# A change to a kernel

A Trainium2 kernel in raw Bass. Each change is traced through the code before it is run; then its result is given, and at the end why.

## The inputs

From the reference program:

~~~python
D_MODEL = 1024
BATCH = 1
SEQ = 256
DEPTH = 2
GRID_W = 64
CTX_LEN = 256
HEAD_DIM = 64
ATTN_DIM = D_MODEL // 2
N_Q_HEADS = ATTN_DIM // HEAD_DIM
N_KV_HEADS = N_Q_HEADS // 4
Q_PER_KV = N_Q_HEADS // N_KV_HEADS
KV_DIM = N_KV_HEADS * HEAD_DIM
GMLP_DIM = D_MODEL - ATTN_DIM
GMLP_GROUP_DIM = 128
N_GMLP_GROUPS = GMLP_DIM // GMLP_GROUP_DIM
CHUNK = 128
MIX_DIM = ATTN_DIM + GMLP_DIM
IN_DIM = ATTN_DIM + 2 * KV_DIM + 2 * GMLP_DIM
FF_DIM = 4 * D_MODEL
Q_BLOCK = 128
ROPE_THETA = 10000.0
EPS = 1e-6
N_MOD = 6
N_DIFF_HEADS = 4
DIFF_V_DIM = 2 * HEAD_DIM
DIFF_QK = N_DIFF_HEADS * 2 * HEAD_DIM
DIFF_WIDTH = N_DIFF_HEADS * DIFF_V_DIM
N_FOX_HEADS = 8
FOX_WIDTH = N_FOX_HEADS * HEAD_DIM
N_BUCKETS = 32
MAX_DISTANCE = 128
N_KEYS = 128
N_EXPERTS = N_KEYS * N_KEYS
PEER_HEADS = 8
PEER_TOPK = 16
PEER_QDIM = 256
PEER_HALF = PEER_QDIM // 2
TOKEN_BLOCK = 128
IN_SIZES = (DIFF_QK, DIFF_QK, DIFF_WIDTH, FOX_WIDTH, FOX_WIDTH, FOX_WIDTH, N_FOX_HEADS, D_MODEL, D_MODEL)
def setup_inputs(seed=0):
    out = dict(first_inputs(seed))
    for name, value in second_inputs(seed + 1).items():
        if name != "x":
            out[name + "_2"] = value
    return out
def setup_inputs(seed=0):
    import zlib
    import numpy as np
    out = dict(_drawn_inputs(seed))
    spreads = {}
    factors = {'norm1_g': 4.072,
     'q_norm_g': 8.0,
     'k_norm_g': 8.0,
     'gmlp_norm_g': 6.82,
     'b_spatial': 6.988,
     'norm2_g': 2.834,
     'norm1_g_2': 7.261,
     'b_forget_2': 8.0,
     'diff_lambda_2': 8.0,
     'diff_subln_g_2': 52.488,
     'norm2_g_2': 59.383,
     'final_norm_g_2': 8.412}
    for name, (base, spread) in spreads.items():
        noise = np.random.default_rng([zlib.crc32(name.encode()), seed]).standard_normal(out[name].shape)
        drawn = base * np.exp(spread * noise) if base else spread * noise
        out[name] = __import__('jax').numpy.asarray(drawn.astype(out[name].dtype))
    for name, factor in factors.items():
        out[name] = (out[name] * factor).astype(out[name].dtype)
    return out
~~~

## The kernel

This version passes the check below. Parts that the changes do not touch are left out, as marked.

~~~python
import math
from contextlib import ExitStack
import numpy as np
import concourse.bass as bass
from concourse import mybir
F32 = mybir.dt.float32
U32 = mybir.dt.uint32
ALU = mybir.AluOpType
ACT = mybir.ActivationFunctionType
AX = mybir.AxisListType
P = 128
D = 1024
KD = D // P
LAYERS = 2
LAT = 2
TILES = 4
SEQ = LAT * P
HD = 64
AH, AKV = 8, 2
QW, KVW, GW = 512, 128, 512
ZW = QW + 2 * KVW
FF = 4 * D
EPS = 1e-6
CH = 512
SLOTS = 4
SCALE = HD ** -0.5
DH, FH = 4, 8
W2IN = 5128
FFCOL = 3072
PH, TOPK, NK = 8, 16, 128
NE = NK * NK
VECTORS, CONSTS = 7, 9
CHUNKS_A, CHUNKS_B = 68, 18
PICKS = PH * TOPK
ROWS = 16
HALF = ROWS // 2
NEG = -1.0e30
REL = 384
def t5_bucket(dist, buckets=32, far=128):
    n = np.maximum(dist, 0)
    exact = buckets // 2
    nf = np.maximum(n, 1).astype(np.float32)
    large = exact + (np.log(nf / np.float32(exact)) / np.float32(math.log(far / exact))
                     * np.float32(buckets - exact)).astype(np.int32)
    return np.where(n < exact, n, np.minimum(large, buckets - 1))
# ... lines 46 to 70 left out
def build(nc, A, out):
    ctx = ExitStack()
    with ctx:
        ctx.enter_context(nc.allow_non_contiguous_dma("small strided loads"))
        def sb(name, shape, dt=F32):
            return ctx.enter_context(nc.sbuf_tensor(name, shape, dt))
        def sem(name):
            return ctx.enter_context(nc.semaphore(name))
        def spread(ap, axis, n):
            ap = ap.unsqueeze(axis)
            shape = list(ap.shape)
            shape[axis] = n
            return ap.broadcast_to(shape)
        ring = sb("ring", [P, SLOTS, KD * CH])
        x = sb("x", [P, TILES, D])
        hT = sb("hT", [P, KD, TILES * P])
        big = sb("big", [P, 16384])
# ... lines 88 to 110 left out
        layerE = sb("layerE", [P, 1])
        gcol = sb("gcol", [P, KD])
        iota = sb("iota", [P, 16])
        rel = sb("rel", [33, DH])
        bfc = sb("bfc", [FH, 1])
        picks = sb("picks", [P, LAT, PICKS], U32)
        gates = sb("gates", [P, LAT, PICKS])
        dots = sb("dots", [P, LAT, PICKS])
        d16 = sb("d16", [P, ROWS])
        pick_now = sb("pick_now", [P, 2, HALF], U32)
        bias_rows = nc.dram_tensor("bias_rows", [DH, P, REL], F32).ap()
# ... lines 122 to 147 left out
        yT = hT[:, 4:8, :].rearrange("p a (b t) -> p (a b) t", b=2)
        mT = xn[:, :, :].rearrange("p a (b t) -> p (a b) t", b=4)
        qq = big[:, 0:4096].rearrange("p (a t) -> p a t", a=2 * PH)
        sc = big[:, 4096:8192].rearrange("p (t a n) -> p t a n", t=LAT, a=2 * PH)
        w1 = big[:, 8192:10240]
        w2 = big[:, 10240:12288]
        tv = big[:, 14336:14592].rearrange("p (a n) -> p a n", n=16)
        tif = big[:, 14592:14848].rearrange("p (a n) -> p a n", n=16)
        bv = big[:, 14848:14976].rearrange("p (a n) -> p a n", n=16)
        bf = big[:, 14976:15232].rearrange("p (c a n) -> p c a n", c=2, n=16)
        ei = big[:, 15232:15488].rearrange("p (c n) -> p c n", c=2)
        ti = big[:, 15488:15744].bitcast(U32).rearrange("p (a n) -> p a n", n=16)
        bp = big[:, 15744:15872].bitcast(U32).rearrange("p (a n) -> p a n", n=16)
        bi = big[:, 15872:16128].bitcast(U32).rearrange("p (c a n) -> p c a n", c=2, n=16)
        expert = big[:, :].rearrange("p (s n) -> p s n", s=ROWS)
        diag = hT[:, 0:3, :].rearrange("p a (b n) -> p (a b) n", n=P)
        junk = [xn[:, 0, :], hT[:, 6:8, :].rearrange("p a n -> p (a n)")]
        acc = xn[:, 1, :]
        ttok = gate[:, 0, :, :]
        bias = gate[:, 1, 0, :].rearrange("p (h n) -> p h n", h=DH)
# ... lines 168 to 175 left out
        bank = [ctx.enter_context(nc.psum_tensor(f"bank{i}", [P, 512], F32)) for i in range(8)]
        FIRST = ["col", "rel", "mod", "modT", "gate", "xTv", "xTs", "z", "ws", "qkT", "sp", "s",
                 "pT", "o", "mT", "y", "f1", "f2"]
        SECOND = {"BxTv": 4, "BxTs": 4, "proj": 36, "ff": 1, "sk": 1, "Bs": 32, "BpT": 24, "Bo": 4,
                  "yT": 4, "mg": 8, "By": 4, "q2": 16, "sc": 8, "acc": 2}
        filled = {f: sem("filled_" + f) for f in FIRST + list(SECOND)}
        emptied = {f: sem("emptied_" + f) for f in FIRST + list(SECOND)}
        landed = [sem(f"chunk_landed{i}") for i in range(SLOTS)]
        chunk_used = sem("chunk_used")
        vectors_in, consts_in, x_in, bmod_in, wide_in = sem("vectors_in"), sem("consts_in"), sem("x_in"), sem("bmod_in"), sem("wide_in")
        bias_out, bias_in, final_in = sem("bias_out"), sem("bias_in"), sem("final_in")
        cond_zero, modA_ready = sem("cond_zero"), sem("modA_ready")
        xn_ready, qn_ready, vn_ready = sem("xn_ready"), sem("qn_ready"), sem("vn_ready")
        nm_ready, pv_done, mix_ready = sem("nm_ready"), sem("pv_done"), sem("mix_ready")
        layer_done = sem("layer_done")
        result_ready, out_done = sem("result_ready"), sem("out_done")
        row_in = [sem(f"row_in{i}") for i in range(ROWS)]
        VROWS = [j for j in range(ROWS) if j % 4 == 3]
        PROWS = [j for j in range(ROWS) if j % 4 != 3]
        NV, NP, RUN = len(VROWS), len(PROWS), PICKS // ROWS
        PER = {"Bxn": 4, "ff_z": 1, "ff_e": 1, "c_ready": 1, "p_ready": 32, "w_ready": 8,
# ... lines 197 to 201 left out
        S = {f: sem(f) for f in PER}
# ... lines 203 to 206 left out
            def __init__(self):
                self.layer, self.n, self.held = None, {}, [None] * 8
            def at(self, n, name):
                return n if self.layer is None else self.layer * PER[name] + n
            def next(self, fam):
                self.n[fam] = self.n.get(fam, 0) + 1
                return self.at(self.n[fam], fam)
            def freed(self, b):
                if self.held[b] is None:
                    return (consts_in, 16 * CONSTS) if self.layer is None else (layer_done, self.layer + 1)
                old, n = self.held[b]
                return emptied[old], self.at(n, old)
            def claim(self, fam, b):
                self.n[fam] = self.n.get(fam, 0) + 1
                self.held[b] = (fam, self.n[fam])
                return bank[b]
            def new_layer(self, layer):
                self.layer, self.n, self.held = layer, {}, [None] * 8
# ... lines 225 to 230 left out
        GROUP_OF = [g for g, (kind, *_) in enumerate(GROUPS) for _ in range(2 - kind)]
        LAST_GROUP = [3, 7, 15, 23]
        BETWEEN = [("ff", 0, 0)] + [("cols", c, i) for c in (3, 4) for i in range(4)]
        BETWEEN += [("rows", 5, t) for t in range(LAT)] + [("cols", c, i) for c in range(6, 10) for i in range(4)]
        assert len(BETWEEN) == len(GROUPS) + 3
        COLUMN = {0: 0, 1: 1, 3: 2, 4: 3}
        SHIFTS = [[(kind, half) for kind in COLUMN for half in range(2) if (2 * kind + half) % 4 == g] for g in range(4)]
        @block.sync
        def _(sp):
            count = 0
            def put(src, slot):
                k, w = src.shape[1], src.shape[2]
                dst = ring[:, slot, 0:k * w].rearrange("p (k n) -> p k n", k=k)
                sp.dma_start(dst, src).then_inc(landed[slot], 16)
            def chunk(src):
                nonlocal count
                if count >= SLOTS:
                    sp.wait_ge(chunk_used, count - SLOTS + 1)
                put(src, count % SLOTS)
                count += 1
            def mod_chunk(layer, c):
                chunk(A["w_mod"][layer].rearrange("(k p) n -> p k n", p=P)[:, :, c * CH:(c + 1) * CH])
# ... lines 253 to 273 left out
            with sp.Fori(0, LAYERS) as l:
                c = 0
                def chunk_of_layer(src):
                    nonlocal c
                    sp.wait_ge(chunk_used, l * CHUNKS_B + CHUNKS_A + max(0, c - SLOTS + 1))
                    sp.nop(nofuse=True)
                    put(src, c % SLOTS)
                    c += 1
                def of_layer(name):
                    w = A[name].rearrange("l (k p) n -> l p k n", p=P)
                    return w[bass.ds(l, 1)].rearrange("l p k n -> (l p) k n")
                w = of_layer("w_in_2")
                for a in (0, 512, 1024, 1536, 2048, 2560, 3080, 3592, 4104, 4616):
# ... lines 287 to 293 left out
                assert c == CHUNKS_B
            sp.wait_ge(result_ready, 1)
            sp.dma_start(out.rearrange("o (t p) n -> (o p) t n", p=P), xn[:, :, :]).then_inc(out_done, 16)
            sp.wait_ge(out_done, 16)
        @block.gpsimd
        def _(pool):
            me = Side()
            def load(dst, src, s):
                pool.dma_start(dst, src).then_inc(s, 16)
            load(onehot, A["onehot"], consts_in)
            load(rel[0:32, :], A["rel_bias_2"], consts_in)
# ... lines 305 to 309 left out
            for layer in range(LAYERS):
                if layer:
                    pool.wait_ge(emptied["sp"], me.at(TILES, "sp"))
                for c in range(12):
                    q = 32 * (c % 4)
                    load(bmod[c // 4][q:q + 2, :], A["b_mod"][layer:layer + 1, c * CH:(c + 1) * CH].broadcast_to([2, CH]),
                         bmod_in)
                pool.wait_ge(emptied["mod"], me.at(12 * (layer + 1), "mod"))
                for a in range(AH + AKV):
                    g = A["q_norm_g" if a < AH else "k_norm_g"][layer:layer + 1]
# ... lines 320 to 322 left out
                if layer == 0:
                    pool.wait_ge(emptied["rel"], 1)
                    load(bias_rows, spread(brow, 1, P), bias_out)
            pool.wait_ge(bias_out, 16)
            pool.wait_ge(layer_done, 1)
            load(bias, bass.AP(tensor=bias_rows.tensor, offset=P - 1, ap=[[REL - 1, P], [P * REL, DH], [1, SEQ]]), bias_in)
            load(mask, A["mask"], bias_in)
            pool.sem_inc(S["free_v"], ROWS)
            pool.sem_inc(S["free_p"], NP)
            with pool.Fori(0, LAYERS) as l:
                me.new_layer(l)
                pool.wait_ge(layer_done, me.at(1, "layer_done"))
                def of_layer(name):
                    return A[name][bass.ds(l, 1)]
# ... lines 337 to 342 left out
                load(subln, of_layer("diff_subln_g_2").broadcast_to([P, P]), S["small_in"])
                load(sk, A["sub_keys_2"].rearrange("l a n d -> l n a d")[bass.ds(l, 1)]
                     .rearrange("l n a d -> (l n) a d"), S["small_in"])
                load(wide[:, :], of_layer("norm2_g_2").broadcast_to([P, D]), S["gain_in"])
                pool.wait_ge(S["picked"], me.at(LAT, "picked"))
                for t in range(LAT):
                    for v, name in enumerate(("expert_u_2", "expert_v_2")):
                        table = A[name].rearrange("l e n -> (l e) n")
                        base_v = t * (PICKS + NV * RUN) + v * PICKS
                        base_p = t * NP * RUN
                        if v:
                            pool.wait_ge(S["free_v"], me.at(ROWS + base_v - HALF, "free_v"))
                        elif t:
                            pool.wait_ge(S["free_v"], me.at(ROWS + base_v - NV // 2, "free_v"))
                            pool.wait_ge(S["free_p"], me.at(NP + base_p - NP // 2, "free_p"))
                        pool.nop(nofuse=True)
                        with pool.Fori(0, RUN) as i:
                            for half in range(2):
                                rate = NV if v else ROWS
                                pool.wait_ge(S["free_v"], me.at(i * rate + ROWS + base_v - rate + rate // 2 * (half + 1), "free_v"))
                                if v:
                                    pool.wait_ge(S["free_p"], me.at(i * NP + base_p + NP // 2 * (half + 1), "free_p"))
                                elif half:
                                    pool.wait_ge(S["free_p"], me.at(NP + base_p, "free_p"))
                                pool.tensor_copy(pick_now[:, half, :],
                                                 picks[:, t, bass.ds(i * ROWS + half * HALF, HALF)]
                                                 ).then_inc(S["picks_now"], 1)
                                pool.wait_ge(S["picks_now"], me.at(i * 2 + (2 * t + v) * 2 * RUN + half + 1, "picks_now"))
                                pool.nop(nofuse=True)
                                for j in range(HALF):
                                    s = half * HALF + j
                                    pool.indirect_dma_start(
                                        out=expert[:, s, :], out_offset=None, in_=table,
                                        in_offset=bass.IndirectOffsetOnAxis(ap=pick_now[:, half, j:j + 1], axis=0),
                                    ).then_inc(row_in[s], 16)
            pool.wait_ge(layer_done, 1 + LAYERS)
            load(wide[:, :], A["final_norm_g_2"].rearrange("(o n) -> o n", o=1).broadcast_to([P, D]), final_in)
        @block.tensor
        def _(pe):
            me = Side()
            chunks = 0
            def next_chunk():
                nonlocal chunks
                slot, n = chunks % SLOTS, chunks // SLOTS + 1
                if me.layer is None:
                    pe.wait_ge(landed[slot], 16 * n)
                else:
                    before = len(range(slot, CHUNKS_A, SLOTS))
                    pe.wait_ge(landed[slot], me.at(16 * (n + before), f"landed{slot}"))
                chunks += 1
                return slot
            def fill(fam, ins):
                ins.then_inc(filled[fam], 1)
            read = 0
            def used(m=1):
                nonlocal read
                read += m
            def tell(ins):
                nonlocal read
                if read:
                    ins.then_inc(chunk_used, read)
                    read = 0
            def norm_T(fams, source, ready, tiles, name=None, first=0):
                for t in range(tiles):
                    pe.wait_ge(ready, me.at(first + t + 1, name))
                    for half, fam in enumerate(fams):
                        pe.wait_ge(*me.freed((2 * t + half) % 8))
                        o = me.claim(fam, (2 * t + half) % 8)
                        for b in range(4):
                            k = 4 * half + b
                            last = nc.tensor.transpose(o[:, b * P:(b + 1) * P], source(t)[:, k * P:(k + 1) * P], eye[:, :])
                            if b == 0:
                                tell(last)
                        fill(fam, last)
            def product(o, lhs, rhs):
                n = len(lhs)
                last = None
                for k in range(n):
                    last = nc.tensor.matmul(o, lhs[k], rhs[k], start=k == 0, stop=k == n - 1)
                    if k == 0 and n == KD:
                        tell(last)
                return last
# ... lines 425 to 447 left out
            for layer in range(LAYERS):
                NT = TILES if layer == 0 else LAT
# ... lines 450 to 520 left out
                N = NT * AH
# ... lines 522 to 608 left out
            with pe.Fori(0, LAYERS) as l:
# ... lines 610 to 616 left out
                def columns(fam, b, slot, block):
                    pe.wait_ge(*me.freed(b % 8))
                    o = me.claim(fam, b % 8)
                    fill(fam, product(o[:, 0:SEQ],
                                      [ring[:, slot, k * CH + block * P:k * CH + (block + 1) * P] for k in range(KD)],
                                      [h2[:, k, :] for k in range(KD)]))
                def tokens(b, slot, t):
                    pe.wait_ge(*me.freed(b % 8))
                    o = me.claim("proj", b % 8)
                    fill("proj", product(o[:, :], [h2[:, k, t * P:(t + 1) * P] for k in range(KD)],
                                         [ring[:, slot, k * CH:(k + 1) * CH] for k in range(KD)]))
# ... lines 628 to 757 left out
                for t in range(LAT):
                    outs = [bank[2 * t], bank[2 * t + 1]]
                    if t == 0:
                        pe.wait_ge(emptied["sc"], me.at(8, "sc"))
                    for half in range(2):
                        nc.tensor.matmul(outs[half][:, :], eye[:, :], x[:, t, half * CH:(half + 1) * CH],
                                         start=True, stop=False, skip_group_check=True)
                    with pe.Fori(0, RUN) as i:
                        for n, j in enumerate(PROWS):
                            pe.wait_ge(row_in[j], me.at(i * 16 + (2 * t + 1) * RUN * 16 + 16, "row_in"))
                            pe.wait_ge(S["diag_ready"], me.at(i * NP + t * NP * RUN + n + 1, "diag_ready"))
                            for half in range(2):
                                last = nc.tensor.matmul(outs[half][:, :], diag[:, n, :],
# ... lines 771 to 779 left out
        def _(act):
            me = Side()
            def free(fam, ins):
                ins.then_inc(emptied[fam], 1)
            def load(dst, src, s):
                act.dma_start(dst, src).then_inc(s, 16)
# ... lines 786 to 800 left out
            for layer in range(LAYERS):
                NT = TILES if layer == 0 else LAT
# ... lines 803 to 810 left out
                def norm_evac(which, tiles):
                    act.wait_ge(modA_ready, layer + 1)
                    for t in range(tiles):
                        act.wait_ge(filled["xTs"], me.next("xTs"))
                        for i in range(4):
                            k = 4 + i
                            last = nc.scalar.activation(hT[:, k, t * P:(t + 1) * P],
                                                        bank[(2 * t + 1) % 8][:, i * P:(i + 1) * P], ACT.Identity,
                                                        bias=modcol[:, 2 * which, k, t // 2:t // 2 + 1],
                                                        scale=modA[:, which, k, t // 2:t // 2 + 1])
                        free("xTs", last)
# ... lines 822 to 850 left out
                N = NT * AH
# ... lines 852 to 875 left out
            with act.Fori(0, LAYERS) as l:
# ... lines 877 to 884 left out
                def projected(c, i, b):
                    act.wait_ge(filled["proj"], me.next("proj"))
                    if c >= 6:
                        ins = nc.scalar.activation(sig[:, c // 8, c % 2 * 4 + i, :], bank[b][:, 0:SEQ], ACT.Sigmoid)
                    elif c % 3 == 2:
                        ins = nc.scalar.activation(dfv[:, c // 3, i, :], bank[b][:, :], ACT.Copy)
                    else:
                        ins = nc.scalar.activation(dfT[:, c // 3 * 2 + c % 3, i, :], bank[b][:, 0:SEQ], ACT.Copy,
                                                   scale=SCALE if c % 3 == 0 else 1.0)
                    free("proj", ins)
# ... lines 895 to 940 left out
                for c in range(5):
# ... lines 942 to 945 left out
                    if c >= 1:
                        for t in range(LAT):
                            act.wait_ge(filled["sc"], me.next("sc"))
                            b = 4 * (c % 2) + t if c < 4 else 4 + t
                            free("sc", nc.scalar.activation(sc[:, t, 4 * c - 4:4 * c, :],
                                                            bank[b][:, :].rearrange("p (a n) -> p a n", a=4), ACT.Copy))
                for t in range(LAT):
                    act.wait_ge(S["gate_z"], me.at(t + 1, "gate_z"))
                    nc.scalar.activation(gates[:, t, :], gates[:, t, :], ACT.Exp).then_inc(S["gate_e"], 1)
                for t in range(LAT):
                    act.wait_ge(S["dotted"], me.at(t + 1, "dotted"))
                    nc.scalar.activation(dots[:, t, :], dots[:, t, :], ACT.Gelu).then_inc(S["acted"], 1)
                    act.wait_ge(S["weighed"], me.at(t + 1, "weighed"))
                    with act.Fori(0, RUN) as i:
                        for n, j in enumerate(PROWS):
                            act.wait_ge(S["free_p"], me.at(i * NP + t * NP * RUN + n + 1, "free_p"))
                            nc.scalar.activation(diag[:, n, :], eye[:, :], ACT.Copy,
                                                 scale=dots[:, t, bass.ds(i * ROWS + j, 1)]).then_inc(S["diag_ready"], 1)
        @block.vector
        def _(dve):
            me = Side()
            v = nc.vector
            def flush():
                return dve.drain()
            def free(fam, ins):
                ins.then_inc(emptied[fam], 1)
# ... lines 972 to 987 left out
            def row_stats(tiles):
                for t in range(tiles):
                    v.tensor_tensor_reduce(out=xn[:, t % 2, :], in0=x[:, t, :], in1=x[:, t, :], scale=1.0,
                                           scalar=0.0, op0=ALU.mult, op1=ALU.add, accum_out=ss[:, t:t + 1])
                    if t % 2:
                        flush()
                rstd(rst[:, 0:tiles], ss[:, 0:tiles], D)
            def row_norm(t, o):
                return v.tensor_scalar(o, x[:, t, :], rst[:, t:t + 1], None, ALU.mult)
# ... lines 997 to 1021 left out
            for layer in range(LAYERS):
                NT = TILES if layer == 0 else LAT
# ... lines 1024 to 1057 left out
                def heads(ap, t):
                    return ap[:, (0 if t < NT else AH) * HD:(AH + AKV) * HD].rearrange("p (h n) -> p h n", n=HD)
                def head_stats(t):
                    return st[:, t * 10 + (0 if t < NT else AH):t * 10 + 10]
# ... lines 1062 to 1121 left out
                for t in range(NT):
                    dve.wait_ge(filled["sp"], me.next("sp"))
                    for g in range(4):
                        at = slice(g * P, (g + 1) * P)
# ... lines 1126 to 1130 left out
                N = NT * AH
                def attn_out(t):
                    w = rs[:, t * AH:(t + 1) * AH]
                    dve.wait_ge(pv_done, units + (t + 1) * AH)
                    v.reciprocal(rr[:, :], w)
                    flush()
                    free("o", v.tensor_tensor(z[:, t, 0:512].rearrange("p (h n) -> p h n", n=HD),
                                              bank[6 + t % 2][:, :].rearrange("p (h n) -> p h n", n=HD),
                                              spread(rr[:, :], 2, HD), ALU.mult))
                    flush().then_inc(mix_ready, 1)
# ... lines 1141 to 1152 left out
                def gated(fam, which, at, banks):
                    for half in range(2):
                        for t in range(NT):
                            dve.wait_ge(filled[fam], me.next(fam))
                            cut = slice(half * CH, (half + 1) * CH)
                            tmp = xn[:, t % 2, 0:CH]
                            free(fam, v.tensor_tensor(tmp, bank[banks(half, t)][:, :], gate[:, which, t // 2, cut], ALU.mult))
                            flush()
                            v.tensor_tensor(x[:, t, cut], x[:, t, cut], tmp, ALU.add)
                            flush()
# ... lines 1163 to 1177 left out
                gated("f2", 1, 0, lambda half, t: half * NT + t)
            v.memset(layerE[:, :], 0.0)
            flush().then_inc(layer_done, 1)
            dve.wait_ge(bias_in, 32)
            with dve.Fori(0, LAYERS) as l:
                me.new_layer(l)
                v.tensor_copy(gcol[:, :], cols[:, bass.ds(l * KD + 48, KD)])
                flush()
                row_stats(LAT)
# ... lines 1187 to 1304 left out
                def top16(src, spare, o, where, n, w):
                    s = [src[:, i * w:(i + 1) * w] for i in range(n)]
                    r = [spare[:, i * w:(i + 1) * w] for i in range(n)]
                    for i in range(n):
                        v.max(out=o[:, i, 0:8], in_=s[i])
                    flush()
                    for i in range(n):
                        v.max_index(out=where[:, i, 0:8], in_max=o[:, i, 0:8], in_values=s[i])
                        v.match_replace(out=r[i], in_to_replace=o[:, i, 0:8], in_values=s[i], imm_value=-3.0e38)
                    flush()
                    for i in range(n):
                        v.max(out=o[:, i, 8:16], in_=r[i])
                    flush()
                    for i in range(n):
                        v.max_index(out=where[:, i, 8:16], in_max=o[:, i, 8:16], in_values=r[i])
                    flush()
                for c in range(4):
                    for t in range(LAT):
                        dve.wait_ge(emptied["sc"], me.at(2 * c + t + 1, "sc"))
                        dve.nop(nofuse=True)
                        top16(sc[:, t, 4 * c:4 * c + 4, :].rearrange("p a n -> p (a n)"), w1, tv, ti, 4, NK)
                        v.tensor_copy(tif[:, 0:4, :], ti[:, 0:4, :])
                        for h in range(2):
                            v.tensor_tensor(w1[:, h * 256:(h + 1) * 256].rearrange("p (a b) -> p a b", a=16),
                                            spread(tv[:, 2 * h, :], 2, 16), spread(tv[:, 2 * h + 1, :], 1, 16), ALU.add)
                        flush()
                        top16(w1, w2, bv, bp, 2, 256)
                        mine = slice(32 * c, 32 * c + 32)
                        v.tensor_single_scalar(bi[:, 0, 0:2], bp[:, 0:2], 4, ALU.logical_shift_right)
                        v.tensor_single_scalar(bi[:, 1, 0:2], bp[:, 0:2], 15, ALU.bitwise_and)
                        v.tensor_tensor(gates[:, t, mine].rearrange("p (h n) -> p h n", n=16), bv[:, 0:2],
                                        bv[:, 0:2, 0:1].broadcast_to([P, 2, 16]), ALU.subtract)
                        flush()
                        v.tensor_copy(bf[:, :, 0:2], bi[:, :, 0:2])
                        flush()
                        for a in range(2):
                            one = w1[:, a * 512:(a + 1) * 512]
                            v.tensor_tensor(one.rearrange("p (a b) -> p a b", b=16),
                                            spread(bf[:, a, 0:2].rearrange("p h n -> p (h n)"), 2, 16),
                                            spread(iota[:, :], 1, 32), ALU.is_equal)
                        flush()
                        for a in range(2):
                            for h in range(2):
                                wv = w1[:, a * 512 + h * 256:a * 512 + (h + 1) * 256].rearrange("p (a b) -> p a b", a=16)
                                v.tensor_tensor(wv, wv, spread(tif[:, 2 * h + a, :], 1, 16), ALU.mult)
                        flush()
                        v.tensor_reduce(ei[:, 0, 0:64], w1[:, 0:1024].rearrange("p (a b) -> p a b", b=16), AX.X, ALU.add)
                        flush()
                        v.tensor_scalar(ei[:, 1, 0:32], ei[:, 0, 0:32], float(NK), layerE[:, :], ALU.mult, ALU.add)
                        flush()
                        v.tensor_tensor(ei[:, 1, 0:32], ei[:, 1, 0:32], ei[:, 0, 32:64], ALU.add)
                        flush()
                        pick = v.tensor_copy(picks[:, t, mine], ei[:, 1, 0:32])
                        if c == 3:
                            pick.then_inc(S["picked"], 1)
                flush().then_inc(S["gate_z"], LAT)
                for t in range(LAT):
                    dve.wait_ge(S["gate_e"], me.at(t + 1, "gate_e"))
                    gt = gates[:, t, :].rearrange("p (h n) -> p h n", n=16)
                    v.tensor_reduce(rr[:, :], gt, AX.X, ALU.add)
                    flush()
                    v.reciprocal(rr[:, :], rr[:, :])
                    flush()
                    v.tensor_tensor(gt, gt, spread(rr[:, :], 2, 16), ALU.mult)
                    flush()
                for t in range(LAT):
                    with dve.Fori(0, RUN) as i:
                        for j in range(ROWS):
                            dve.wait_ge(row_in[j], me.at(i * 16 + 2 * t * RUN * 16 + 16, "row_in"))
                            v.tensor_tensor_reduce(out=junk[j % 2], in0=expert[:, j, :], in1=ttok[:, t, :], scale=1.0,
                                                   scalar=0.0, op0=ALU.mult, op1=ALU.add, accum_out=d16[:, j:j + 1]
                                                   ).then_inc(S["free_v"], 1)
                            if j % 2:
                                flush()
# ... lines 1379 to 1382 left out
                    dve.wait_ge(S["acted"], me.at(t + 1, "acted"))
                    v.tensor_tensor(dots[:, t, :], dots[:, t, :], gates[:, t, :], ALU.mult)
                    flush().then_inc(S["weighed"], 1)
                    with dve.Fori(0, RUN) as i:
                        for j in VROWS:
                            dve.wait_ge(row_in[j], me.at(i * 16 + (2 * t + 1) * RUN * 16 + 16, "row_in"))
                            v.scalar_tensor_tensor(acc, expert[:, j, :], dots[:, t, bass.ds(i * ROWS + j, 1)], acc,
                                                   ALU.mult, ALU.add).then_inc(S["free_v"], 1)
                            flush()
                    flush().then_inc(S["acc_ready"], 1)
                    if t == LAT - 1:
                        for u in range(LAT):
                            dve.wait_ge(filled["acc"], me.next("acc"))
                            for half in range(2):
                                last = v.tensor_copy(x[:, u, half * CH:(half + 1) * CH], bank[2 * u + half][:, :])
                            free("acc", last)
                    else:
                        dve.wait_ge(filled["acc"], me.at(t + 1, "acc"))
                        dve.nop(nofuse=True)
                v.tensor_scalar(layerE[:, :], layerE[:, :], float(NE), None, ALU.add)
# ... lines 1403 to 1408 left out
                v.tensor_tensor(xn[:, t, :], xn[:, t, :], wide[:, :], ALU.mult)
            flush().then_inc(result_ready, 1)
        return nc
def used():
    raise NotImplementedError
_INS = ["x", "c", "ctx", "c_ctx", "w_mod", "b_mod", "norm1_g", "w_in", "q_norm_g", "k_norm_g",
        "gmlp_norm_g", "w_spatial", "b_spatial", "w_out", "norm2_g", "w_ff1", "w_ff2", "norm1_g_2",
        "w_in_2", "b_forget_2", "diff_lambda_2", "diff_subln_g_2", "w_diff_o_2", "w_fox_o_2",
        "w_out_2", "norm2_g_2", "w_query_2", "sub_keys_2", "expert_u_2", "expert_v_2",
        "rel_bias_2", "final_norm_g_2"]
def kernel(**inputs):
# ... lines 1420 to 1424 left out
    for name, a in {**named, **constants()}.items():
        arrays[f"in_{name}"] = a
        views[name] = nc.dram_tensor(f"in_{name}", a.shape, mybir.dt.from_np(a.dtype), kind="ExternalInput").ap()
    out = nc.dram_tensor("out_x", (1, SEQ, D), F32, kind="ExternalOutput").ap()
# ... lines 1429 to 1432 left out
~~~

## The check

Each version is built for the chip and then run in the instruction-level simulator with its race detector on. The run must end, and the outputs must be finite and agree with the reference within bounds. A version can fail by a data race, a semaphore race, a deadlock, NaN or inf, wrong values, a read of memory that it has not written, or a refusal by the build. The simulator fills memory that was never written with NaN and refuses most reads of bytes that still belong to an earlier tile. The race detector takes semaphore waits and drains, with what follows from them, as order. Queue order serves between TensorE's matmuls and transposes, except in the row-tile case below; on another engine it does not order a compute instruction's write after an earlier compute instruction's read, whatever the distance. It also counts as data races, when nothing orders them, two engines on one PSUM bank and 32-partition quadrant, reads included; two matmuls from different row tiles of one tiling mode into one bank and quadrant; and two Pool instructions in which different Q7 cores both read or both write the same 16 partitions, the cores being counted from each operand's start partition. A wait on an engine's compute instruction covers its earlier compute instructions. Most reads of SBUF or PSUM bytes last written under another tensor's name are refused, padding included.

## Change 1, to the kernel above

~~~diff
--- before.py
+++ after.py
@@ -31,6 +31,7 @@
 NE = NK * NK
 VECTORS, CONSTS = 7, 9
 CHUNKS_A, CHUNKS_B = 68, 18
+SEARCH_SLOT = (CHUNKS_B - 4) % SLOTS
 PICKS = PH * TOPK
 ROWS = 16
 HALF = ROWS // 2
@@ -148,17 +149,19 @@
         yT = hT[:, 4:8, :].rearrange("p a (b t) -> p (a b) t", b=2)
         mT = xn[:, :, :].rearrange("p a (b t) -> p (a b) t", b=4)
         qq = big[:, 0:4096].rearrange("p (a t) -> p a t", a=2 * PH)
-        sc = big[:, 4096:8192].rearrange("p (t a n) -> p t a n", t=LAT, a=2 * PH)
-        w1 = big[:, 8192:10240]
-        w2 = big[:, 10240:12288]
-        tv = big[:, 14336:14592].rearrange("p (a n) -> p a n", n=16)
-        tif = big[:, 14592:14848].rearrange("p (a n) -> p a n", n=16)
-        bv = big[:, 14848:14976].rearrange("p (a n) -> p a n", n=16)
-        bf = big[:, 14976:15232].rearrange("p (c a n) -> p c a n", c=2, n=16)
-        ei = big[:, 15232:15488].rearrange("p (c n) -> p c n", c=2)
-        ti = big[:, 15488:15744].bitcast(U32).rearrange("p (a n) -> p a n", n=16)
-        bp = big[:, 15744:15872].bitcast(U32).rearrange("p (a n) -> p a n", n=16)
-        bi = big[:, 15872:16128].bitcast(U32).rearrange("p (c a n) -> p c a n", c=2, n=16)
+        scratch = ring[:, SEARCH_SLOT, :]
+        scores = [big[:, 4096:6144], scratch[:, 0:2048]]
+        sc = [s.rearrange("p (a n) -> p a n", a=2 * PH) for s in scores]
+        w1 = scratch[:, 2048:3072]
+        w2 = scratch[:, 3072:3584]
+        tv = scratch[:, 3584:3648].rearrange("p (a n) -> p a n", n=16)
+        tif = scratch[:, 3648:3712].rearrange("p (a n) -> p a n", n=16)
+        ti = scratch[:, 3712:3776].bitcast(U32).rearrange("p (a n) -> p a n", n=16)
+        bv = scratch[:, 3776:3808].rearrange("p (a n) -> p a n", n=16)
+        bp = scratch[:, 3808:3840].bitcast(U32).rearrange("p (a n) -> p a n", n=16)
+        bf = scratch[:, 3840:3904].rearrange("p (c a n) -> p c a n", c=2, n=16)
+        bi = scratch[:, 3904:3968].bitcast(U32).rearrange("p (c a n) -> p c a n", c=2, n=16)
+        ei = scratch[:, 3968:4096].rearrange("p (c n) -> p c n", c=2)
         expert = big[:, :].rearrange("p (s n) -> p s n", s=ROWS)
         diag = hT[:, 0:3, :].rearrange("p a (b n) -> p (a b) n", n=P)
         junk = [xn[:, 0, :], hT[:, 6:8, :].rearrange("p a n -> p (a n)")]
@@ -182,6 +185,7 @@
         emptied = {f: sem("emptied_" + f) for f in FIRST + list(SECOND)}
         landed = [sem(f"chunk_landed{i}") for i in range(SLOTS)]
         chunk_used = sem("chunk_used")
+        scratch_free = sem("scratch_free")
         vectors_in, consts_in, x_in, bmod_in, wide_in = sem("vectors_in"), sem("consts_in"), sem("x_in"), sem("bmod_in"), sem("wide_in")
         bias_out, bias_in, final_in = sem("bias_out"), sem("bias_in"), sem("final_in")
         cond_zero, modA_ready = sem("cond_zero"), sem("modA_ready")
@@ -277,6 +281,9 @@
                     nonlocal c
                     sp.wait_ge(chunk_used, l * CHUNKS_B + CHUNKS_A + max(0, c - SLOTS + 1))
                     sp.nop(nofuse=True)
+                    if c == SEARCH_SLOT:
+                        sp.wait_ge(scratch_free, l + 1)
+                        sp.nop(nofuse=True)
                     put(src, c % SLOTS)
                     c += 1
                 def of_layer(name):
@@ -344,8 +351,11 @@
                 load(sk, A["sub_keys_2"].rearrange("l a n d -> l n a d")[bass.ds(l, 1)]
                      .rearrange("l n a d -> (l n) a d"), S["small_in"])
                 load(wide[:, :], of_layer("norm2_g_2").broadcast_to([P, D]), S["gain_in"])
-                pool.wait_ge(S["picked"], me.at(LAT, "picked"))
                 for t in range(LAT):
+                    pool.wait_ge(S["picked"], me.at(t + 1, "picked"))
+                    if t == 0:
+                        pool.wait_ge(emptied["sc"], me.at(8, "sc"))
+                        pool.nop(nofuse=True)
                     for v, name in enumerate(("expert_u_2", "expert_v_2")):
                         table = A[name].rearrange("l e n -> (l e) n")
                         base_v = t * (PICKS + NV * RUN) + v * PICKS
@@ -947,12 +957,11 @@
                         for t in range(LAT):
                             act.wait_ge(filled["sc"], me.next("sc"))
                             b = 4 * (c % 2) + t if c < 4 else 4 + t
-                            free("sc", nc.scalar.activation(sc[:, t, 4 * c - 4:4 * c, :],
+                            free("sc", nc.scalar.activation(sc[t][:, 4 * c - 4:4 * c, :],
                                                             bank[b][:, :].rearrange("p (a n) -> p a n", a=4), ACT.Copy))
                 for t in range(LAT):
                     act.wait_ge(S["gate_z"], me.at(t + 1, "gate_z"))
                     nc.scalar.activation(gates[:, t, :], gates[:, t, :], ACT.Exp).then_inc(S["gate_e"], 1)
-                for t in range(LAT):
                     act.wait_ge(S["dotted"], me.at(t + 1, "dotted"))
                     nc.scalar.activation(dots[:, t, :], dots[:, t, :], ACT.Gelu).then_inc(S["acted"], 1)
                     act.wait_ge(S["weighed"], me.at(t + 1, "weighed"))
@@ -1178,6 +1187,7 @@
                 gated("f2", 1, 0, lambda half, t: half * NT + t)
             v.memset(layerE[:, :], 0.0)
             flush().then_inc(layer_done, 1)
+            dve.drain().then_inc(scratch_free, 1)
             dve.wait_ge(bias_in, 32)
             with dve.Fori(0, LAYERS) as l:
                 me.new_layer(l)
@@ -1312,52 +1322,59 @@
                         v.max_index(out=where[:, i, 0:8], in_max=o[:, i, 0:8], in_values=s[i])
                         v.match_replace(out=r[i], in_to_replace=o[:, i, 0:8], in_values=s[i], imm_value=-3.0e38)
                     flush()
+                    yield
                     for i in range(n):
                         v.max(out=o[:, i, 8:16], in_=r[i])
                     flush()
                     for i in range(n):
                         v.max_index(out=where[:, i, 8:16], in_max=o[:, i, 8:16], in_values=r[i])
                     flush()
+                def search(t, c):
+                    dve.wait_ge(emptied["sc"], me.at(2 * c + t + 1, "sc"))
+                    dve.nop(nofuse=True)
+                    yield from top16(scores[t][:, 4 * c * NK:4 * (c + 1) * NK], w1, tv, ti, 4, NK)
+                    v.tensor_copy(tif, ti)
+                    for h in range(2):
+                        v.tensor_tensor(w1[:, h * 256:(h + 1) * 256].rearrange("p (a b) -> p a b", a=16),
+                                        spread(tv[:, 2 * h, :], 2, 16), spread(tv[:, 2 * h + 1, :], 1, 16), ALU.add)
+                    flush()
+                    yield
+                    yield from top16(w1, w2, bv, bp, 2, 256)
+                    mine = slice(32 * c, 32 * c + 32)
+                    v.tensor_single_scalar(bi[:, 0], bp, 4, ALU.logical_shift_right)
+                    v.tensor_single_scalar(bi[:, 1], bp, 15, ALU.bitwise_and)
+                    v.tensor_tensor(gates[:, t, mine].rearrange("p (h n) -> p h n", n=16), bv,
+                                    bv[:, :, 0:1].broadcast_to([P, 2, 16]), ALU.subtract)
+                    flush()
+                    v.tensor_copy(bf, bi)
+                    flush()
+                    for a in range(2):
+                        one = w1[:, a * 512:(a + 1) * 512]
+                        v.tensor_tensor(one.rearrange("p (a b) -> p a b", b=16),
+                                        spread(bf[:, a].rearrange("p h n -> p (h n)"), 2, 16),
+                                        spread(iota[:, :], 1, 32), ALU.is_equal)
+                    flush()
+                    yield
+                    for a in range(2):
+                        for h in range(2):
+                            wv = w1[:, a * 512 + h * 256:a * 512 + (h + 1) * 256].rearrange("p (a b) -> p a b", a=16)
+                            v.tensor_tensor(wv, wv, spread(tif[:, 2 * h + a, :], 1, 16), ALU.mult)
+                    flush()
+                    yield
+                    v.tensor_reduce(ei[:, 0, :], w1.rearrange("p (a b) -> p a b", b=16), AX.X, ALU.add)
+                    flush()
+                    v.tensor_scalar(ei[:, 1, 0:32], ei[:, 0, 0:32], float(NK), layerE[:, :], ALU.mult, ALU.add)
+                    flush()
+                    v.tensor_tensor(ei[:, 1, 0:32], ei[:, 1, 0:32], ei[:, 0, 32:64], ALU.add)
+                    flush()
+                    pick = v.tensor_copy(picks[:, t, mine], ei[:, 1, 0:32])
+                    if c == 3:
+                        pick.then_inc(S["picked"], 1)
+                        flush().then_inc(S["gate_z"], 1)
+                    yield
                 for c in range(4):
-                    for t in range(LAT):
-                        dve.wait_ge(emptied["sc"], me.at(2 * c + t + 1, "sc"))
-                        dve.nop(nofuse=True)
-                        top16(sc[:, t, 4 * c:4 * c + 4, :].rearrange("p a n -> p (a n)"), w1, tv, ti, 4, NK)
-                        v.tensor_copy(tif[:, 0:4, :], ti[:, 0:4, :])
-                        for h in range(2):
-                            v.tensor_tensor(w1[:, h * 256:(h + 1) * 256].rearrange("p (a b) -> p a b", a=16),
-                                            spread(tv[:, 2 * h, :], 2, 16), spread(tv[:, 2 * h + 1, :], 1, 16), ALU.add)
-                        flush()
-                        top16(w1, w2, bv, bp, 2, 256)
-                        mine = slice(32 * c, 32 * c + 32)
-                        v.tensor_single_scalar(bi[:, 0, 0:2], bp[:, 0:2], 4, ALU.logical_shift_right)
-                        v.tensor_single_scalar(bi[:, 1, 0:2], bp[:, 0:2], 15, ALU.bitwise_and)
-                        v.tensor_tensor(gates[:, t, mine].rearrange("p (h n) -> p h n", n=16), bv[:, 0:2],
-                                        bv[:, 0:2, 0:1].broadcast_to([P, 2, 16]), ALU.subtract)
-                        flush()
-                        v.tensor_copy(bf[:, :, 0:2], bi[:, :, 0:2])
-                        flush()
-                        for a in range(2):
-                            one = w1[:, a * 512:(a + 1) * 512]
-                            v.tensor_tensor(one.rearrange("p (a b) -> p a b", b=16),
-                                            spread(bf[:, a, 0:2].rearrange("p h n -> p (h n)"), 2, 16),
-                                            spread(iota[:, :], 1, 32), ALU.is_equal)
-                        flush()
-                        for a in range(2):
-                            for h in range(2):
-                                wv = w1[:, a * 512 + h * 256:a * 512 + (h + 1) * 256].rearrange("p (a b) -> p a b", a=16)
-                                v.tensor_tensor(wv, wv, spread(tif[:, 2 * h + a, :], 1, 16), ALU.mult)
-                        flush()
-                        v.tensor_reduce(ei[:, 0, 0:64], w1[:, 0:1024].rearrange("p (a b) -> p a b", b=16), AX.X, ALU.add)
-                        flush()
-                        v.tensor_scalar(ei[:, 1, 0:32], ei[:, 0, 0:32], float(NK), layerE[:, :], ALU.mult, ALU.add)
-                        flush()
-                        v.tensor_tensor(ei[:, 1, 0:32], ei[:, 1, 0:32], ei[:, 0, 32:64], ALU.add)
-                        flush()
-                        pick = v.tensor_copy(picks[:, t, mine], ei[:, 1, 0:32])
-                        if c == 3:
-                            pick.then_inc(S["picked"], 1)
-                flush().then_inc(S["gate_z"], LAT)
+                    for _ in search(0, c):
+                        pass
                 for t in range(LAT):
                     dve.wait_ge(S["gate_e"], me.at(t + 1, "gate_e"))
                     gt = gates[:, t, :].rearrange("p (h n) -> p h n", n=16)
@@ -1367,7 +1384,6 @@
                     flush()
                     v.tensor_tensor(gt, gt, spread(rr[:, :], 2, 16), ALU.mult)
                     flush()
-                for t in range(LAT):
                     with dve.Fori(0, RUN) as i:
                         for j in range(ROWS):
                             dve.wait_ge(row_in[j], me.at(i * 16 + 2 * t * RUN * 16 + 16, "row_in"))
@@ -1383,12 +1399,23 @@
                     dve.wait_ge(S["acted"], me.at(t + 1, "acted"))
                     v.tensor_tensor(dots[:, t, :], dots[:, t, :], gates[:, t, :], ALU.mult)
                     flush().then_inc(S["weighed"], 1)
-                    with dve.Fori(0, RUN) as i:
-                        for j in VROWS:
-                            dve.wait_ge(row_in[j], me.at(i * 16 + (2 * t + 1) * RUN * 16 + 16, "row_in"))
-                            v.scalar_tensor_tensor(acc, expert[:, j, :], dots[:, t, bass.ds(i * ROWS + j, 1)], acc,
-                                                   ALU.mult, ALU.add).then_inc(S["free_v"], 1)
-                            flush()
+                    def add_row(i, j):
+                        dve.wait_ge(row_in[j], me.at(i * 16 + (2 * t + 1) * RUN * 16 + 16, "row_in"))
+                        v.scalar_tensor_tensor(acc, expert[:, j, :],
+                                               dots[:, t, bass.ds(i * ROWS + j, 1)], acc,
+                                               ALU.mult, ALU.add).then_inc(S["free_v"], 1)
+                        flush()
+                    if t == 0:
+                        parts = (part for c in range(4) for part in search(1, c))
+                        for i in range(RUN):
+                            for j in VROWS:
+                                add_row(i, j)
+                                next(parts, None)
+                        dve.drain().then_inc(scratch_free, 1)
+                    else:
+                        with dve.Fori(0, RUN) as i:
+                            for j in VROWS:
+                                add_row(i, j)
                     flush().then_inc(S["acc_ready"], 1)
                     if t == LAT - 1:
                         for u in range(LAT):
@@ -1409,8 +1436,6 @@
                 v.tensor_tensor(xn[:, t, :], xn[:, t, :], wide[:, :], ALU.mult)
             flush().then_inc(result_ready, 1)
         return nc
-def used():
-    raise NotImplementedError
 _INS = ["x", "c", "ctx", "c_ctx", "w_mod", "b_mod", "norm1_g", "w_in", "q_norm_g", "k_norm_g",
         "gmlp_norm_g", "w_spatial", "b_spatial", "w_out", "norm2_g", "w_ff1", "w_ff2", "norm1_g_2",
         "w_in_2", "b_forget_2", "diff_lambda_2", "diff_subln_g_2", "w_diff_o_2", "w_fox_o_2",
~~~

### Trace

1. The diff, hunk by hunk.
 - New constant `SEARCH_SLOT = (CHUNKS_B - 4) % SLOTS`.
 - `sc`, `w1`, `w2`, `tv` to `ei` leave `big`. Score half 0 becomes `big[:, 4096:6144]`; half 1 and all scratch go to `ring[:, SEARCH_SLOT, :]`.
 - New semaphore `scratch_free`; SP waits on it when `c == SEARCH_SLOT`.
 - Pool waits on `picked` once per t, and at t = 0 on `emptied["sc"]` for 8.
 - ACT writes `sc[t]`; Exp moves into the loop with Gelu and `diag`.
 - DVE: two extra drains increment `scratch_free`; `top16` and `search` become generators. `search(0, c)` runs first, and `search(1, c)` runs between row additions at t = 0. Gate normalisation moves into the t loop. `gate_z` rises by 1 per t.
 - The module-level `used` stub goes.

2. Slot arithmetic. (18 - 4) % 4 = 2. `put(src, c % SLOTS)` places chunks 14, 15, 16, 17 in slots 2, 3, 0, 1, so the last chunk of a layer in slot 2 is chunk 14. A query projection of 8 × 256 = 2048 columns is four chunks of 512, consistent with chunks 14 to 17; the SP lines naming them are left out, but the `q2` count of 16 equals four chunks of four blocks.

3. Sizes in the slot. 2048 + 1024 + 512 = 3584; `tv` to 3648, `tif` to 3712, `ti` to 3776, `bv` to 3808, `bp` to 3840, `bf` to 3904, `bi` to 3968, `ei` to 4096. KD * CH = 4096, an exact fit with no overlap. `top16` with n = 4, w = 128 needs 512 spare columns of `w1`; with n = 2, w = 256 it needs 512 in `w2`. The one-hot uses 2 × 512 = 1024 of `w1`. The reduction gives 1024 / 16 = 64 values into `ei[:, 0, :]`, which has 64. `bf` is 2 × 2 × 16 = 64. All views remain 4-byte elements in SBUF of the one tensor `ring`, so no foreign name is read.

4. Does the first write into slot 2 race with PE reading chunk 14? ACT's first write to the slot is `sc[1]` after `filled["sc"]`; DVE's first is `tv` after `emptied["sc"]` reaches 1, whose ACT instruction waited on `filled["sc"]`. The first score group (query blocks 0 to 3) needs all four projections of chunk 14, so its PE instruction follows every read of slot 2. A wait on a PE matmul covers PE's earlier matmuls. The chunk's DMA write was ordered through `landed`. Closed by `act.wait_ge(filled["sc"], me.next("sc"))`.

5. Can a later chunk overwrite the scratch? In layer 1, chunks 0 and 1 go to slots 0 and 1. Chunk 2 needs `sp.wait_ge(scratch_free, l + 1)` = 2. The semaphore is 1 before the loop and 2 after layer 0's t = 0 additions, by a drain. That drain follows all search reads, provided the generator is exhausted.

6. Is it exhausted? Yields in one search: first `top16` 1, after sums 1, second `top16` 1, after `is_equal` 1, after the product 1, end 1: six. Four groups give 24. `add_row` calls: RUN * NV = 8 × 4 = 32, each followed by `next(parts, None)`. The 6th, 12th, 18th and 24th calls finish groups 0 to 3; calls 25 to 32 return None. The 24th emits `picked` and `gate_z`. So all work lies before the drain. This closes step 5.

7. Does the SP wait deadlock? For l = 0 it wants 1, given by `dve.drain().then_inc(scratch_free, 1)` after the first model, whose chunks were all issued earlier. For l = 1 it wants 2, met in layer 0 from rows and scores that need no layer 1 chunk. There is no cycle. Every increment comes from DVE in order, so no foreign increment can meet either wait.

8. Pool starts gathers after half 0 only. `expert` covers all of `big`: rows 0 to 3 over `qq`, rows 4 and 5 over `scores[0]`. DVE reads of `scores[0]` precede the `pick` that increments `picked`. `search(0, 3)` waits only for `emptied["sc"]` 7, so could ACT or PE still be active on the last t = 1 group? Pool's wait for 8 closes that: the eighth evacuation follows PE's last `qq` reads and ACT's `qq` writes. `scores[1]` no longer lies in `big`, so gathers cannot hit the half still to be searched.

9. Cycle across engines in t = 0. DVE normalises after `gate_e` 1; ACT gives it after `gate_z` 1, incremented in `search(0, 3)`. DVE takes rows, then `dotted`, `acted`, `weighed`. ACT builds `diag`, PE frees P rows, Pool issues v = 1 gathers with only t = 0 picks. DVE's 32 additions depend on those, not on t = 1 picks. At the 24th, `picked` reaches 2 and `gate_z` 2. Pool leaves t = 0 and waits for 2; ACT leaves its t = 0 `diag` loop and waits for `gate_z` 2, then supplies `gate_e` 2. Layer 1 uses 3 and 4 if both families have two per layer; the PER lines are partly hidden, but the old code added LAT to each per layer. No cycle appears.

10. Data sharing during interleaving. `search(1)` writes `gates[:, 1]` and `picks[:, 1]`; the others use half 0 (`gates[:, 0]` was consumed before `weighed`). Pool's reads of `picks[:, 1]` in the previous layer were followed by gathers whose `row_in` DVE awaited. `layerE` changes only after the t loop. `acc` is in `xn`, away from `ring`. Lines holding the `dots` copy and any clearing of `acc` are left out and unchanged.

11. DVE hazards. The Trainium skill warns that the DRAIN shown after each op does not make a same-engine read after write safe, so explicit `flush()` calls matter. After `top16` ends flushed, `tif` is copied and `w1` written; both inputs are settled. Flushes stand before the second `top16`, before `bf`, between `is_equal` and the product, before the reduction, and through the `ei` chain. A group's `pick` for c < 3 is unflushed, but `add_row` touches neither `ei` nor `picks` and flushes before the next part. For c = 3 its increment is on the pick itself. `add_row` flushes between accumulations in both the unrolled and the looped form.

12. Unrolled indices: `i` is 0, then 3, then 7. Row 3 waits for l·PER + 144 at i = 0 (i*16 + 128 + 16), 192 at i = 3, 256 at i = 7, the same as the former loop. `bass.ds(i * ROWS + j, 1)` gives columns 3, 51 and 115, and the last is 127. `free_v` still gains 32 there. Each `search` wait at 2c + t + 1 is for t = 0: 1, 3, 5, 7 and t = 1: 2, 4, 6, 8, matching ACT's alternating order.

13. Removed stub: PE uses its own inner `used`, and the global one could only raise. Nothing printed calls it.

14. Weighing. No fault was found. The riskiest new access is the search scratch in ring slot 2 against layer 1's chunk 2; `sp.wait_ge(scratch_free, l + 1)` with 24 parts inside 32 calls closes it. The second is the early gathers into `big`, closed by Pool's wait for `emptied["sc"]` 8. Residual doubt lies in hidden aliases of `ring` and `big`. A pass is forecast.

Verdict before the run: it passes the check (chance of passing: 88 in 100).

### Result

The version passed the check.

## Why change 1 passed

A near version failed with a data race:

~~~text
RaceCondition: Single-core race (core 0)
WRITE(big) without proper synchronization with prior op READ(big) which is PE instruction #2805, but this WRITE is only synchronized with PE instructions through #2804. The current op is SDMA packets on SWDGE queue 0 (qPoolDynamic) engines 0,1,2,3,4,5,6,7,8,9,10,11,12,13,14,15 (#70 on engine 0).
Prior Instruction I-4793 :  PE Matmult wait:S[emptied_sc]>=R[PE_tmp_3905] out=[dt.float32@bank5_set:[[512, 128], [1, 128]]] in=[dt.float32@wsT_set:[[512, 128], [1, 128]], dt.float32@big_set+3200:[[16384, 128], [1, 128]]] start_tensor_calc=True stop_tensor_calc=True tile_size=(128, 128) tile_position=(0, 0) 
[cut]
~~~

From that version to this one:

~~~diff
--- before.py
+++ after.py
@@ -281,7 +281,8 @@
                     nonlocal c
                     sp.wait_ge(chunk_used, l * CHUNKS_B + CHUNKS_A + max(0, c - SLOTS + 1))
+                    sp.nop(nofuse=True)
                     if c == SEARCH_SLOT:
                         sp.wait_ge(scratch_free, l + 1)
-                    sp.nop(nofuse=True)
+                        sp.nop(nofuse=True)
                     put(src, c % SLOTS)
                     c += 1
@@ -353,4 +354,7 @@
                 for t in range(LAT):
                     pool.wait_ge(S["picked"], me.at(t + 1, "picked"))
+                    if t == 0:
+                        pool.wait_ge(emptied["sc"], me.at(8, "sc"))
+                        pool.nop(nofuse=True)
                     for v, name in enumerate(("expert_u_2", "expert_v_2")):
                         table = A[name].rearrange("l e n -> (l e) n")
~~~

The easiest place to break is the early start of the gathers. `expert` spans all of `big`, so rows 0 to 3 overwrite `qq` (columns 0 to 4095). The kernel now starts them at `picked` 1 of the layer. That count implies `search(0, 3)`, which waits only for `emptied["sc"]` 2·3+0+1 = 7. The eighth score group, c = 3 at t = 1, may still be reading `qq`.

The near version lacked Pool's `pool.wait_ge(emptied["sc"], me.at(8, "sc"))`. Its message names the pair. A gather writes `big` while PE #2805, a matmul with a 128-column operand at `big_set+3200`, is covered only through #2804. Column 3200 is 12·256+128: block 12 of `qq`, tokens 128 to 255. That is the first read of the eighth group, inside row 3 (3072 to 4095).

The eighth increment comes from ACT's copy, which waits on `filled["sc"]`, so it covers PE's reads. Before the change, `picked` had to reach `LAT`, and the second pick followed a wait for 8. The deciding rule is the check's: semaphore waits order a DMA write after another engine's read. The other difference, on SP, puts a `nop` directly after the `chunk_used` wait and the other `nop` under the `if`, after the `scratch_free` wait; the message does not concern it.

Ring slot 2 is kept by `sp.wait_ge(scratch_free, l + 1)`, given after 24 search parts within 32 row additions. No run shows that wait removed.

The trace in hindsight. The forecast was right. Step 8 decided it: it asked whether `search(0, 3)`, waiting for 7, left the last t = 1 group active, and closed that with Pool's wait for 8. This is the near version's race. No step's conclusion is false, but step 11's reason for the unflushed `pick` fits only `search(1, c)`. Between the groups of `search(0, c)` there is no `add_row`; there the next `top16` flushes before `ei` is written again. The recounts hold: 6·4 = 24 parts, 8·4 = 32 additions, row 3 waits 144, 192 and 256.

Step 2's query chunks, step 4's order of projections before scores, step 8's "ACT's `qq` writes" and step 9's PER counts rest on left-out lines. The pass settles, for the simulator, the doubt about hidden aliases of `ring` and `big` and about a cycle between Pool, ACT and DVE; it settles nothing about the chip.

To carry over. When a consumer is released after the first half of a search instead of both, check which reads of the reused buffer only the second half's wait had covered, and that the new wait counts up to the last of them.
